# A change to a kernel

A Trainium2 kernel in raw Bass. Each change is traced through the code before it is run; then its result is given, and at the end why.

## The inputs

From the reference program:

~~~python
D_MODEL = 1024
BATCH = 1
SEQ = 256
DEPTH = 1
CHUNK = 64
N_HEADS = 8
HEAD_DIM = 64
ATTN_WIDTH = N_HEADS * HEAD_DIM
N_IDX_HEADS = 4
IDX_DIM = 64
TOPK_MAX = 256
Q_BLOCK = 128
POOL_WINDOWS = (2, 4, 8, 16)
N_POOL_GROUPS = 4
POOL_WIDTH = 512
POOL_GROUP = POOL_WIDTH // N_POOL_GROUPS
N_BRANCHES = 2
PEER_HEADS = 8
PEER_QDIM = 128
PEER_HALF = PEER_QDIM // 2
N_KEYS = 128
N_EXPERTS = N_KEYS * N_KEYS
PEER_TOPK = 16
TOKEN_BLOCK = 128
EPS = 1e-6
IN_SIZES = (ATTN_WIDTH, HEAD_DIM, HEAD_DIM, N_IDX_HEADS * IDX_DIM, IDX_DIM, N_IDX_HEADS, POOL_WIDTH, N_BRANCHES * D_MODEL)
IN_WIDTH = sum(IN_SIZES)
D_RNN = 1344
RNN_BLOCKS = 16
RNN_BLOCK_W = D_RNN // RNN_BLOCKS
RNN_CONV_W = 4
LRU_C = 8.0
N_HEADS_2 = 16
N_KV = 4
GROUP = N_HEADS_2 // N_KV
CMP_LEN = 32
CMP_STRIDE = 16
CMP_HIDDEN = 128
SEL_LEN = 64
N_SELECT = 16
WINDOW = 512
Q_BLOCK_2 = 64
D_FF = 3 * D_MODEL
FFN_CONV_W = 3
NEG = -1e30
FORCE = 1e6
_drawn_inputs = setup_inputs
def setup_inputs(seed=0):
    out = dict(first_inputs(seed))
    for name, value in second_inputs(seed + 1).items():
        if name != "x":
            out[name + "_2"] = value
    return out
def setup_inputs(seed=0):
    import zlib
    import numpy as np
    out = dict(_drawn_inputs(seed))
    spreads = {}
    factors = {'g_norm1': 2.867,
     'g_q': 8.0,
     'g_k': 8.0,
     'g_ik': 4.374,
     'norm1_g_2': 6.183,
     'rg_b_a_2': 25.105,
     'rg_b_x_2': 8.0,
     'q_norm_g_2': 8.0,
     'k_cmp_norm_g_2': 46.894,
     'k_slc_norm_g_2': 8.0,
     'k_win_norm_g_2': 8.0,
     'cmp_pe_k_2': 8.0,
     'cmp_pe_v_2': 22.74,
     'norm2_g_2': 13.347,
     'ffn_conv_b_2': 13.43,
     'rnn_conv_b_2': 3.92}
    for name, (base, spread) in spreads.items():
        noise = np.random.default_rng([zlib.crc32(name.encode()), seed]).standard_normal(out[name].shape)
        drawn = base * np.exp(spread * noise) if base else spread * noise
        out[name] = jnp.asarray(drawn.astype(out[name].dtype))
    for name, factor in factors.items():
        out[name] = (out[name] * factor).astype(out[name].dtype)
    return out
~~~

## The kernel

This version passes the check below. Parts that the changes do not touch are left out, as marked.

~~~python
from contextlib import ExitStack
import numpy as np
import concourse.bass as bass
from concourse import mybir
from concourse.alu_op_type import AluOpType as ALU
ACT = mybir.ActivationFunctionType
F32 = mybir.dt.float32
F32R = mybir.dt.float32r
U32 = mybir.dt.uint32
AX_X = mybir.AxisListType.X
P = 128
S = 256
T = S // P
D = 1024
KC = D // P
NB = 512
BLK = KC * NB
QUARTERS = 4
QUARTER = BLK // QUARTERS
RING = 4
EPS = 1e-6
HD = 64
# ... lines 23 to 41 left out
TW = 3 * RW // 2
RT_N = -(-RN // TW)
RG_N = -(-RB // 3)
GATES = 48
H2, KV = 16, 4
KC2, VC2, KS2, VS2, KW2, VW2, MR2, MA2 = 1024, 1280, 1536, 1792, 2048, 2304, 2560, 3584
# ... lines 48 to 62 left out
NCOL = _at
# ... lines 64 to 87 left out
SPLIT = [NAME_AT[b].rstrip("0123456789") in ("in", "pq", "u", "v", "rx", "ry", "z", "ro", "ao", "oo", "fg", "fv",
# ... lines 89 to 91 left out
def build_program(nc, a, out):
    ctx = ExitStack()
    with ctx:
        names = {}
        def sem(name):
            if name not in names:
                names[name] = ctx.enter_context(nc.semaphore(name))
            return names[name]
        def sb(name, shape, dt=F32):
            return ctx.enter_context(nc.sbuf_tensor(name, shape, dt))
# ... lines 102 to 106 left out
        region = sb("region", [P, NK * S])
        ring = sb("ring", [P, RING, QUARTER])
        high = sb("high", [P, RING, QUARTER], F32R)
        low = sb("low", [P, RING, QUARTER], F32R)
        X = sb("X", [P, T, D])
        hTh = sb("hTh", [P, KC, S], F32R)
        hTl = sb("hTl", [P, KC, S], F32R)
        ident = sb("ident", [P, P])
        identr = sb("identr", [P, P], F32R)
        iota = sb("iota", [P, P])
        ones = sb("ones", [P, P])
        cols = sb("cols", [P, NCOL])
        onehot = sb("onehot", [P, 3, 2, NB], F32R)
        gate_rest = sb("gate_rest", [P, S])
        adaT = sb("adaT", [P, 48])
# ... lines 122 to 127 stand in the diff
            return cols[0:n, o:o + 1]
        def carve(start):
            at = [start]
            def take(*shape):
                n = int(np.prod(shape))
                v = region[:, at[0]:at[0] + n]
                at[0] += n
                assert at[0] <= NK * S, at[0]
                if len(shape) == 2:
                    v = v.rearrange("p (a b) -> p a b", a=shape[0])
                if len(shape) == 3:
                    v = v.rearrange("p (a b c) -> p a b c", a=shape[0], b=shape[1])
                if len(shape) == 4:
                    v = v.rearrange("p (a b c d) -> p a b c d", a=shape[0], b=shape[1], c=shape[2])
                return v
            return take
        take = carve(0)
        acc = take(2, NB)
        gate1 = take(D)
        XN1 = take(T, D)
        Z = take(T, Z1B * NB)
        N1 = take(T, D)
# ... lines 150 to 153 left out
        brow = take(D)
# ... lines 155 to 172 left out
        take = carve(80 * S)
# ... lines 174 to 192 left out
        take = carve(0)
        Z2 = take(T, Z2W)
        C2 = take(704)
        NSG = take(T, 48)
        XN2 = take(T, D)
# ... lines 198 to 200 left out
        at_rt = T * Z2W + 704 + T * 48 + T * D + S + 2 * RT_N * S
        RT = take(RT_N, S)
        IT = take(RT_N, S)
        GATE_ROWS = slice(96, 96 + GATES // 2)
        GATE_IN = XN2.rearrange("p t d -> p (t d)")[:, 0:2 * S].rearrange("p (k s) -> p k s", k=2)
        M2 = XN2
        N2 = take(T, D)
        QT2 = take(KC, S)
        KT2 = take(KC, S)
        st2 = take(3, 48)
        HID = take(2, P)
# ... lines 212 to 214 left out
        cst = take(4, 32)
        PEB = take(2)
        asm2 = take(3, 3, 4)
        trir = onehot[:, 0, 0, 0:P]
        take = carve(at_rt)
        CT2 = take(2, KV + 1, S)
        LB2 = take(3, 2, NB)
        take = carve(at_rt + 2 * RT_N * S + T * D)
        SQ2 = take(T, 1536)
        PZ = N2
        PZT = CT2.rearrange("p a g s -> p (a g s)")[:, 0:KC * S].rearrange("p (c s) -> p c s", c=KC)
        PT2 = XC.rearrange("p b s -> p (b s)")[:, 0:2 * 4 * S].rearrange("p (u e k) -> p u e k", u=2, e=2)
        take = carve(0)
        GV = take(FT, S)
        CG = take(4, S)
        CV = take(4, S)
# ... lines 231 to 250 left out
        def wait_used(eng, name, q=QUARTERS - 1):
            b = quarter_no(name, q)
            if SPLIT[b]:
                eng.wait_ge(multiplied[b % RING], nth_split(b))
            else:
                eng.wait_ge(left[b % RING], b // RING + 1)
# ... lines 257 to 263 left out
        def product(pe, out_, stat, mov, start, stop, **kw):
            if not isinstance(stat, Pair):
                return pe.matmul(out_, stat, mov, start=start, stop=stop, **kw)
            (sh, sl), (mh, ml) = tuple(stat), tuple(mov)
            pe.matmul(out_, sh, mh, start=start, stop=False, **kw)
# ... lines 269 to 275 stand in the diff
        def kept_by(tag, n):
            return sum(KEPT.get(other, 0) for other in TURNS[:TURNS.index(tag)]) + n
        NORMS = ("n1", "n2", "n3", "n4")
        HALVES = {"n1": ((0, 0), (0, 1), (1, 0), (1, 1)), "n2": ((0, 0), (1, 0), (0, 1), (1, 1)),
                  "n3": ((0, 0), (0, 1), (1, 0), (1, 1)), "n4": ((0, 0), (1, 0), (0, 1), (1, 1))}
# ... lines 281 to 291 left out
        ROOT_ORDER = (slice(8, RT_N), slice(0, 4), slice(4, 8))
# ... lines 293 to 311 left out
        def units2():
            for t in range(T):
                for hp in range(H2 // 2):
                    g = 2 * hp // (H2 // KV)
                    yield dict(t=t, n=(t + 1) * P, hp=hp,
                               q=[QT2[lo:lo + HD, hp, t * P:(t + 1) * P] for lo in (0, HD)],
                               k=[KT2[lo:lo + HD, g:2 * KV:KV, 0:(t + 1) * P] for lo in (0, HD)],
                               v=[[[Z2[:, j, vo + g * HD:vo + (g + 1) * HD] for j in range(t + 1)]
# ... lines 320 to 328 left out
        def _(sp_):
# ... lines 330 to 334 left out
            sp_.dma_start(cols[:, :], a["cols"]).then_inc(small, 16)
            sp_.dma_start(ident[:, :], a["consts"][:, 0:P]).then_inc(small, 16)
# ... lines 337 to 348 left out
            for t in range(T):
                for half in range(2):
                    sp_.wait_ge(sem("result_ready"), 2 * t + half + 1)
                    cs = slice(half * NB, (half + 1) * NB)
                    sp_.dma_start(out[t * P:(t + 1) * P, cs], X[:, t, cs]).then_inc(sem("x_moved"), 16)
            sp_.wait_ge(sem("x_moved"), 16 * 4)
# ... lines 355 to 363 stand in the diff
                    if c % 2:
                        last.then_inc(sem("turned"), 1)
            def ada(j):
# ... lines 367 to 381 left out
            def token_major(name, src, bank, per=2, rows=P, first=True, last=True, inner=NB, c0=0, norm=None,
                            bank_done=None, quarters=range(QUARTERS), mixed=False):
                for h in quarters[:-2] if bank_done else quarters:
                    wait_quarter(name, h)
                    if norm:
                        pe.wait_ge(sem("norm_split"), nth_norm(norm, KC // 2, (per * h + per + 1) // 2))
                    if mixed:
                        pe.wait_ge(sem("mixed_split"), h + 1)
                    w = slot(name, h, inner)
                    for t in range(T):
                        for o in range(inner // NB):
                            for i in range(per):
                                c = c0 + per * h + i
                                ins = product(pe, PS[:, bank(t, o), :], src[0:rows, c, t * P:(t + 1) * P],
                                              w[0:rows, i, o * NB:(o + 1) * NB],
                                              start=first and h == 0 and i == 0,
                                              stop=last and h == QUARTERS - 1 and i == per - 1)
                    free_slot(name, h, ins)
                if not bank_done:
                    return
                pair = (QUARTERS - 2, QUARTERS - 1)
                for h in pair:
                    wait_quarter(name, h)
                outs = [(t, o) for t in range(T) for o in range(inner // NB)]
                for t, o in outs:
                    for h in pair:
                        for i in range(per):
                            c = c0 + per * h + i
                            ins = product(pe, PS[:, bank(t, o), :], src[0:rows, c, t * P:(t + 1) * P],
                                          slot(name, h, inner)[0:rows, i, o * NB:(o + 1) * NB], start=False,
                                          stop=last and h == pair[1] and i == per - 1)
                        if (t, o) == outs[-1]:
                            free_slot(name, h, ins)
                    if (t, o) != outs[-1]:
                        ins.then_inc(sem(bank_done), 1)
# ... lines 417 to 430 left out
            def attention(tag):
                units, nb, LB, PT, asm = ATTN[tag]
                n = len(units)
                def logits(u):
# ... lines 435 to 440 left out
                    for e in range(2):
                        if tag == "a1":
                            pe.wait_ge(sem("chosen"), x["t"] + 1)
                            dst, mask = banks[:, e, 0, :], bias1[:, x["t"], 0:x["n"]]
                        else:
                            dst = banks[:, e, :, x["n"] - P:x["n"]]
# ... lines 447 to 496 left out
            pe.wait_ge(sem("turned_kept"), kept_by("qk1", KC))
# ... lines 498 to 533 left out
            pe.wait_ge(sem("turned_kept"), kept_by("m1", KC))
# ... lines 535 to 582 left out
            def gates(g):
# ... lines 584 to 588 left out
                for j in range(4):
                    dst = PS[:, 4 + g % 2, j * P:(j + 1) * P]
# ... lines 591 to 635 left out
            transposes("n3", XN2, "norm_scaled", nth_norm("n3", T, T))
            for i in range(RT_N):
                if i >= 8:
                    pe.wait_ge(sem("conv_done"), i - 3)
                free_slot("rx", i, feature_major("rx", i, TW, PS[0:TW, x_bank(i), 0:S], norm="n3" if i == 0 else None))
            for n in range(RT_N):
# ... lines 642 to 648 left out
                for k in range(2):
                    for i, tile in enumerate(tiles):
# ... lines 651 to 660 left out
            def z2(i):
                if i < 2:
                    pe.wait_ge(sem("r_kept"), RT_N - 1 + i)
                if 1 <= i < 4:
                    pe.wait_ge(sem("rec_out"), 2 * i - 1)
# ... lines 666 to 692 stand in the diff
                w = slot("cmp", q, P)
                ls = range(q % 2 * CLEN // 4, (q % 2 + 1) * CLEN // 4)
                for l in ls:
                    last = pe.matmul(PS[:, kv, 0:(KV + 1) * NCMP], w[:, l % (CLEN // 4), :],
                                     CT2[:, kv, :, 2 * l:2 * l + CSTEP * (NCMP - 1) + 1:CSTEP],
# ... lines 698 to 700 left out
            def ro(i):
                for n in RO_PARTS[i]:
                    pe.wait_ge(sem("fours_split"), n // 4 + 1)
                    wait_quarter("ro", n)
                    w = slot("ro", n, D)
                    for t in range(T):
                        for o in range(T):
                            ins = product(pe, PS[:, 4 + 2 * t + o, :], hT[:, n % 8, t * P:(t + 1) * P],
                                          w[:, 0, o * NB:(o + 1) * NB], start=(n == 0), stop=(n == RT_N - 1))
                    free_slot("ro", n, ins)
            pe.wait_ge(sem("z2_kept"), 2 * Z2B)
# ... lines 712 to 714 left out
            pe.matmul(PS[0:HD, 0, 128:128 + HD], HID[:, 0, 0:HD], w2k, start=True, stop=True)
            pe.matmul(PS[:, 1, 128:128 + HD], HID[:, 1, :], w2v, start=True, stop=True).then_inc(sem("cmp_made"), 1)
            ro(1)
            pe.wait_ge(sem("kcmp_normed"), 1)
            pe.transpose(PS[:, 2, 0:HD], kcmp[0:HD, 1, :], ident[0:HD, 0:HD]).then_inc(sem("kcmp_turned"), 1)
            ro(2)
            pe.wait_ge(sem("kcmp_kept"), 1)
            for t in range(T):
                for h in range(H2):
                    lo, g = HD * (h % 2), h // (H2 // KV)
                    o = (t * H2 // 2 + h // 2) * 16
                    last = pe.matmul(PS[:, 3 * (h % 2), o:o + 16],
                                     QT2[lo:lo + HD, h // 2, t * P:(t + 1) * P],
# ... lines 728 to 730 left out
            transposes("pz", PZ, "cmp_probs", 1)
            pe.wait_ge(sem("turned_kept"), kept_by("pz", KC))
            pe.wait_ge(sem("rec_gated"), 4)
            cmp_values(0)
# ... lines 735 to 744 stand in the diff
                    if f >= 2:
                        pe.wait_ge(sem(f"{name}_read"), 4 * (f - 1))
                    for q in range(QUARTERS):
                        ins = feature_major(f"{name}{f}", q, P, PS[:, ffn_bank(f) + 2 * w_ + q // 2,
                                                                   (q % 2) * S:(q % 2 + 1) * S],
                                            norm="n4" if f == w_ == q == 0 else None)
                        free_slot(f"{name}{f}", q, ins)
            pe.wait_ge(sem("fv_read"), 4 * (F_B - 1))
            for i in range(6):
                pe.wait_ge(sem("gated_split"), i + 1)
                token_major(f"dn{i}", down_slot(i), lambda t, o: 4 + 2 * t + o, per=1, first=(i == 0), last=(i == 5),
                            inner=D, bank_done="down_done" if i == 5 else None)
        @block.scalar
        def _(act):
            steps = [0]
            def link(ins):
                steps[0] += 1
                ins.then_inc(sem("act_step"), 1)
                act.wait_ge(sem("act_step"), steps[0])
# ... lines 764 to 770 left out
            def ahead(name, q=QUARTERS - 1, n=RING - 1):
                while rounding[0] <= min(quarter_no(name, q) + n, N_QUARTERS - 1):
                    if SPLIT[rounding[0]]:
                        round_quarter(rounding[0])
                    rounding[0] += 1
            def wait_product(name, q=QUARTERS - 1):
                ahead(name, q)
                wait_used(act, name, q)
            def sumsq(tag, XN, ready=None):
                act.activation(tiny[:, 12:13], ones[:, 0:1], ACT.Sqrt)
                for n, (t, half) in enumerate(HALVES[tag]):
                    if ready:
                        act.wait_ge(sem(ready), n + 1)
# ... lines 784 to 787 left out
                act.activation(tiny[:, 4:4 + T], tiny[:, 2:2 + T], ACT.Sqrt).then_inc(sem("norm_root"), 1)
                act.wait_ge(sem("norm_inverse"), nth_norm(tag, 1, 1))
                act.activation(XN[:, 0, :], X[:, 0, :], ACT.Copy, scale=tiny[:, 6:7]).then_inc(sem("norm_scaled"), 1)
            def split_high(tag, scale=None):
                for c in range(0, KC, 2):
                    if scale:
                        act.wait_ge(sem("turned"), turned_by(tag, c // 2 + 1))
# ... lines 795 to 800 left out
            def keep_turned(tag, dst, scale=None, shift=None):
                for c in range(KC // 2):
                    act.wait_ge(sem("turned"), turned_by(tag, c // 2 + 1))
                    kw = {}
                    if scale:
                        kw["scale"] = scale(c)
                    if shift:
                        kw["bias"] = shift(c)
                    act.activation(dst[:, c, :], PS[:, c // 2, (c % 2) * S:(c % 2 + 1) * S],
                                   ACT.Identity if kw else ACT.Copy, **kw).then_inc(sem("turned_kept"), 1)
            def attention(tag):
                units, nb, LB, PT, asm = ATTN[tag]
                n = len(units)
                def exps(u):
# ... lines 815 to 819 left out
                    for e in range(2):
                        for r in range(nb):
                            i = nb * e + r
                            act.activation(rows[:, e, r, :], banks[:, e, r, :], ACT.Exp,
                                           bias=asm[:, 0, u % 3, i:i + 1],
# ... lines 825 to 839 left out
            def keep_out2(t):
                act.wait_ge(sem("a2_values"), (t + 1) * H2 // 2)
                for i in range(2):
                    act.activation(hTh[:, 4 * i:4 * i + 4, t * P:(t + 1) * P],
# ... lines 844 to 849 stand in the diff
            act.wait_ge(sem("ada_kept"), 1)
            later = sem("later_loaded")
            act.dma_start(band, a["band"].rearrange("p (t g s) -> p t g s", t=T, g=4)).then_inc(later, 16)
            act.dma_start(wpool, a["wpool"].rearrange("p (g d) -> p g d", g=4)).then_inc(later, 16)
# ... lines 854 to 856 left out
            split_high("n1")
# ... lines 858 to 868 left out
            ahead("in2", 1)
            act.wait_ge(sem("qk1_meansq"), 2)
            act.activation(st1[:, 1, :], st1[:, 0, :], ACT.Sqrt).then_inc(sem("qk1_root"), 1)
            z1(2)
            ahead("in3", 0)
            keep_turned("qk1", NT1, lambda c: col("gain1", c))
            z1(3)
            ahead("in4", 0)
# ... lines 877 to 883 left out
            ahead("in5", 1)
# ... lines 885 to 890 left out
            for g in range(4):
                act.activation(poolT[:, g, :], PS[:, g // 2, (g % 2) * S:(g % 2 + 1) * S], ACT.Copy,
                               scale=col("spool", g)).then_inc(sem("pool_kept"), 1)
# ... lines 894 to 994 left out
            for n in range(RT_N):
# ... lines 996 to 1000 left out
                act.activation(RT[0:TW, n, :], PS[0:TW, 4 + n % 4, 0:S], ACT.Sigmoid,
                               bias=col("ba", n, TW)).then_inc(sem("rgate_kept"), 1)
                act.activation(IT[0:TW, n, :], PS[0:TW, 4 + n % 4, S:2 * S], ACT.Sigmoid,
                               bias=col("bx", n, TW)).then_inc(sem("rgate_kept"), 1)
# ... lines 1005 to 1007 left out
            def decay(n):
                act.activation(decay_at(n), RT[0:TW, n, :], ACT.Exp,
                               scale=sp[0:TW, 6, n:n + 1]).then_inc(sem("decay_exp"), 1)
            def root(n):
                act.wait_ge(sem("decay_exp"), TILE_ORDER.index(n) + 1)
                act.activation(RT[0:TW, n, :], RT[0:TW, n, :], ACT.Tanh,
                               scale=sp[0:TW, 7, n:n + 1]).then_inc(sem("tanh_done"), 1)
            def tiles(b, j):
                return b[0:TW, j, :].rearrange("p b s -> p (b s)")
            for i in range(RT_N):
                wait_product("ry", i)
                act.activation(RGT[0:TW, i, :], PS[0:TW, y_bank(i), 0:S], ACT.Copy).then_inc(sem("r_kept"), 1)
                if i == RT_N - 1:
                    act.activation(GATE_IN[GATE_ROWS, 1, :], PS[GATE_ROWS, y_bank(i), 0:S],
                                   ACT.Copy).then_inc(sem("gates_kept"), 1)
# ... lines 1023 to 1028 left out
                else:
# ... lines 1030 to 1032 left out
                    act.activation(tiles(XC, ROOT_ORDER[j]), tiles(RT, ROOT_ORDER[j]),
                                   ACT.Sqrt).then_inc(sem("root_tanh"), 1)
            for j in range(3):
                ahead("z0", j)
# ... lines 1037 to 1039 left out
            def z2(i):
                wait_product(f"z{i}")
                for t in range(T):
                    act.activation(Z2[:, t, i * NB:(i + 1) * NB], PS[:, z_bank(i, t), :],
                                   ACT.Copy).then_inc(sem("z2_kept"), 1)
            z2(0)
            z2(1)
            def squares(o, src, n, blocks):
# ... lines 1048 to 1076 stand in the diff
                act.activation(Z2[:, t, MR2:MR2 + 2 * D], Z2[:, t, MR2:MR2 + 2 * D],
                               ACT.Sigmoid).then_inc(sem("sig2"), 1)
            act.wait_ge(sem("gates_kept"), 3)
            act.activation(NSG[:, :, :], NSG[:, :, :], ACT.Sigmoid).then_inc(sem("gates_kept"), 1)
            wait_product("cmp")
            act.wait_ge(sem("pe_bias"), 1)
            hk = HID[:, 0, 0:HD].rearrange("p (g i) -> p g i", g=KV)[:, :, 0:NCMP]
            act.activation(hk, PS[:, 0, 0:KV * NCMP].rearrange("p (g i) -> p g i", g=KV), ACT.Gelu_apprx_tanh,
                           bias=PEB[:, 0:1]).then_inc(sem("hidden_kept"), 1)
            for dup in range(2):
                hv = HID[:, 1, dup * HD:(dup + 1) * HD].rearrange("p (g i) -> p g i", g=KV)[:, :, 0:NCMP]
                act.activation(hv, PS[:, 1, 0:KV * NCMP].rearrange("p (g i) -> p g i", g=KV), ACT.Gelu_apprx_tanh,
                               bias=PEB[:, 1:2]).then_inc(sem("hidden_kept"), 1)
            ahead("ro", 3)
            act.wait_ge(sem("kcmp_meansq"), 1)
            act.activation(cst[0:HD, 1, 0:1], cst[0:HD, 0, 0:1], ACT.Sqrt).then_inc(sem("kcmp_root"), 1)
            ahead("ro", RT_N - 1, n=0)
# ... lines 1094 to 1096 left out
            keep_turned("pz", PZT)
            ahead("ao0", 0)
            attention("a2")
            keep_out2(1)
            for half in range(2):
                for q in range(QUARTERS):
                    ahead(f"ao{half}", q)
            for c in range(0, KC, 2):
                act.wait_ge(sem("turned"), turned_by("m2", c // 2 + 1))
                act.activation(hTh[:, c:c + 2, :], PS[:, c // 2, :].rearrange("p (c s) -> p c s", c=2),
                               ACT.Copy).then_inc(sem("mixed_rounded"), 1)
            for half in range(2):
                for q in range(QUARTERS - half):
                    ahead(f"oo{half}", q)
            sumsq("n4", XN4, "x3_ready")
            split_high("n4", lambda c: col("n2", c))
# ... lines 1113 to 1136 left out
        def _(dve):
            steps = [0]
            def link(ins):
                steps[0] += 1
                ins.then_inc(sem("dve_step"), 1)
                dve.wait_ge(sem("dve_step"), steps[0])
            def scaled(tag, XN):
# ... lines 1144 to 1148 left out
                dve.reciprocal(tiny[:, 6:6 + T], tiny[:, 4:4 + T]).then_inc(sem("norm_inverse"), 1)
                dve.wait_ge(sem("norm_inverse"), nth_norm(tag, 1, 1))
                dve.tensor_scalar(XN[:, 1, :], X[:, 1, :], tiny[:, 7:8], None, ALU.mult).then_inc(sem("norm_scaled"), 1)
            def split_low(tag, scale, shift=None):
                def shifted(c):
                    dve.wait_ge(sem("turned"), turned_by(tag, c // 2 + 1))
# ... lines 1155 to 1181 left out
            def keep_turned(tag, dst, scale=None, shift=None):
                for c in range(KC // 2, KC):
                    dve.wait_ge(sem("turned"), turned_by(tag, c // 2 + 1))
                    src = PS[:, c // 2, (c % 2) * S:(c % 2 + 1) * S]
                    if scale and shift:
                        ins = dve.tensor_scalar(dst[:, c, :], src, scale(c), shift(c), ALU.mult, ALU.add)
                    elif scale:
                        ins = dve.tensor_scalar(dst[:, c, :], src, scale(c), None, ALU.mult)
                    else:
                        ins = dve.tensor_copy(dst[:, c, :], src)
                    ins.then_inc(sem("turned_kept"), 1)
            def attention(tag):
                units, nb, LB, PT, asm = ATTN[tag]
                n = len(units)
                def largest(u):
                    x = units[u]
                    dve.wait_ge(sem(f"{tag}_logits"), u + 1)
                    dve.tensor_reduce(asm[:, 0, u % 3, :].rearrange("p (e r) -> p e r", e=2), logit_banks(u, x, nb),
                                      AX_X, ALU.max, negate=True).then_inc(sem(f"{tag}_negmax"), 1)
                def norm(u):
                    x = units[u]
                    rows, scale = pair_rows(LB, u % 3, x, nb), asm[:, 2, u % 3, :]
# ... lines 1204 to 1212 left out
                    dve.tensor_tensor(rows, rows, bc(s4, ax, x["n"]), ALU.mult).then_inc(sem(f"{tag}_norm"), 1)
# ... lines 1214 to 1229 left out
            def keep_out2(t):
                for i in range(2):
                    dve.wait_ge(sem("attn2_rounded"), 2 * t + i + 1)
                    cs, qs = slice(4 * i, 4 * i + 4), slice(t * P, (t + 1) * P)
                    dve.tensor_tensor(hTl[:, cs, qs], PS[:, 6 + i, :].rearrange("p (c q) -> p c q", c=4),
                                      hTh[:, cs, qs].bitcast(F32), ALU.subtract).then_inc(sem("attn2_split"), 1)
            def bc(ap, axis, n):
                v = ap.unsqueeze(axis)
                shape = list(v.shape)
                shape[axis] = n
                return v.broadcast_to(shape)
            def ada(j):
                if j in (2, 3):
                    dve.wait_ge(sem("ada_summed"), j - 1)
                for q in range(QUARTERS):
# ... lines 1245 to 1248 left out
                    for c in range(2):
                        if q == c == 0:
                            ins = dve.tensor_scalar(ada_acc(j), w[:, 0, :], col("cT", 0), None, ALU.mult)
                        else:
                            ins = dve.scalar_tensor_tensor(ada_acc(j), w[:, c, :], col("cT", 2 * q + c),
                                                           ada_acc(j), ALU.mult, ALU.add)
                        if c == 0:
                            link(ins)
# ... lines 1257 to 1262 stand in the diff
            dve.tensor_tensor(s[0], lam, s[2], ALU.max).then_inc(sem("lam_abs"), 1)
            scaled("n1", XN1)
            ada(0)
            dve.wait_ge(sem("lam_exp"), 1)
            link(dve.tensor_scalar(s[3], s[1], 2.0, None, ALU.add))
            link(dve.reciprocal(s[4], s[3]))
# ... lines 1269 to 1282 left out
            link(dve.tensor_tensor(adaT[:, 0:16], PS[:, 7, 0:16], cols[:, COL["bada"][0]:COL["bada"][0] + 16], ALU.add))
            dve.scalar_tensor_tensor(adaT[:, 8:16], adaT[:, 8:16], 1.0, cols[:, COL["g1"][0]:COL["g1"][0] + 8],
                                     ALU.add, ALU.mult).then_inc(sem("ada_kept"), 1)
            dve.wait_ge(sem("ada_kept"), 1)
            split_low("n1", lambda c: adaT[:, 8 + c:9 + c], lambda c: adaT[:, c:c + 1])
            ada(6)
            dve.wait_ge(sem("sq1"), 2 * T)
            link(dve.tensor_reduce(st1[:, 2, :], sq1.rearrange("p t (h d) -> p (t h) d", d=HD), AX_X, ALU.add))
            sums, means = (st1[:, i, :].rearrange("p (t h) -> p t h", t=T) for i in (2, 0))
            dve.tensor_scalar(means[:, :, 0:H1], sums[:, :, 0:H1], 1.0, HD * EPS, ALU.mult,
                              ALU.add).then_inc(sem("qk1_meansq"), 1)
            dve.tensor_scalar(means[:, :, H1:], sums[:, :, H1:], 1.0 / HD, EPS, ALU.mult,
                              ALU.add).then_inc(sem("qk1_meansq"), 1)
            dve.wait_ge(sem("qk1_root"), 1)
            link(dve.reciprocal(st1[:, 2, :], st1[:, 1, :]))
# ... lines 1298 to 1310 left out
            for t in range(T):
                n = (t + 1) * P
                dve.wait_ge(sem("index_relu"), 2 * (t + 1))
                for h in range(HI):
                    src = PS[:, 2 * t + h % 2, (h // 2) * S:(h // 2) * S + n]
                    weight = Z[:, t, IW1 + h:IW1 + h + 1]
# ... lines 1317 to 1346 left out
            for t in range(T):
                for half in range(2):
                    o = half * NB
                    res = PS[:, 2 * t + half, :]
# ... lines 1351 to 1366 left out
            for half in range(2):
                wait_used(dve, f"out{half}")
                for t in range(T):
                    o = half * NB
                    res = PS[:, 4 + 2 * t + half, :]
# ... lines 1372 to 1476 left out
            for t in range(T):
                for half in range(2):
# ... lines 1479 to 1483 left out
                    res = PS[:, 4 + 2 * t + half, :]
# ... lines 1485 to 1490 left out
            for n in range(RT_N):
                wait_used(dve, "rx", n)
                src = PS[0:TW, x_bank(n), :]
                if n == RT_N - 1:
                    dve.tensor_copy(GATE_IN[GATE_ROWS, 0, :],
                                    PS[GATE_ROWS, x_bank(n), 0:S]).then_inc(sem("gates_kept"), 1)
                link(dve.tensor_scalar(XC[0:TW, n, :], src[:, 0:S], col("cw", 3 * RT_N + n, TW), col("cb", n, TW),
                                       ALU.mult, ALU.add))
                for k in (1, 2, 3):
                    ins = dve.scalar_tensor_tensor(XC[0:TW, n, k:S], src[:, 0:S - k],
                                                   col("cw", (3 - k) * RT_N + n, TW), XC[0:TW, n, k:S],
# ... lines 1502 to 1508 left out
            for j in range(3):
                ts = slice(4 * j, min(4 * j + 4, RT_N))
# ... lines 1511 to 1529 left out
            pairs = [slice(2 * p, 2 * p + 2) for p in PAIR_ORDER]
# ... lines 1531 to 1533 left out
            for p in (3, 4):
                lengths(pairs[p])
            for p in (1, 2, 3, 4):
                recurrent_out(pairs[p])
# ... lines 1538 to 1586 stand in the diff
            link(dve.tensor_copy(kcmp[0:HD, 0, 0:HD], PS[0:HD, 0, 128:128 + HD]))
            link(dve.tensor_copy(vcmp, PS[:, 1, 128:128 + HD]))
            link(dve.tensor_tensor(kcmp[0:HD, 0, HD:P], kcmp[0:HD, 0, 0:HD], kcmp[0:HD, 0, 0:HD], ALU.mult))
            link(dve.tensor_reduce(cst[0:HD, 0, 1:2], kcmp[0:HD, 0, HD:P], AX_X, ALU.add))
            dve.tensor_scalar(cst[0:HD, 0, 0:1], cst[0:HD, 0, 1:2], 1.0 / HD, EPS, ALU.mult,
                              ALU.add).then_inc(sem("kcmp_meansq"), 1)
            dve.wait_ge(sem("kcmp_root"), 1)
            link(dve.reciprocal(cst[0:HD, 0, 2:3], cst[0:HD, 1, 0:1]))
# ... lines 1595 to 1598 left out
            dve.tensor_scalar(kcmp[:, 2, 0:HD], PS[:, 2, 0:HD], col("gainkc"), None,
# ... lines 1600 to 1602 left out
            for t in range(T):
                l3 = LC[:, t, :].rearrange("p (h i) -> p h i", h=H2)
                for e in range(2):
                    p3 = PS[:, 3 * e, t * P:(t + 1) * P].rearrange("p (h i) -> p h i", h=H2 // 2)
                    link(dve.tensor_tensor(l3[:, e:H2:2, :], p3, bc(cneg[:, t, :], 1, H2 // 2), ALU.add))
# ... lines 1608 to 1614 stand in the diff
            for t in range(T):
                l3 = LC[:, t, :].rearrange("p (h i) -> p h i", h=H2)
                link(dve.tensor_reduce(cst[:, 2, t * 16:(t + 1) * 16], l3, AX_X, ALU.add))
                link(dve.reciprocal(cst[:, 3, t * 16:(t + 1) * 16], cst[:, 2, t * 16:(t + 1) * 16]))
                link(dve.tensor_tensor(cst[:, 3, t * 16:(t + 1) * 16], cst[:, 3, t * 16:(t + 1) * 16],
                                       NSG[:, t, 0:48:3], ALU.mult))
                link(dve.tensor_tensor(l3, l3, bc(c01[:, t, :], 1, H2), ALU.mult))
                link(dve.tensor_tensor(l3, l3, bc(cst[:, 3, t * 16:(t + 1) * 16], 2, 16), ALU.mult))
                pz = PZ[:, t, :].rearrange("p (h k) -> p h k", h=H2)
                for g in range(KV):
                    link(dve.tensor_copy(pz[:, 4 * g:4 * g + 4, 16 * g:16 * g + 16], l3[:, 4 * g:4 * g + 4, :]))
# ... lines 1626 to 1628 left out
            dve.wait_ge(sem("turned"), turned_by("n3", KC // 2))
            for t in range(T):
                for half in range(2):
                    o = half * NB
                    dve.tensor_tensor(M2[:, t, o:o + NB], PS[:, 4 + 2 * t + half, :], Z2[:, t, MR2 + o:MR2 + o + NB],
                                      ALU.mult).then_inc(sem("rec_gated"), 1)
            dve.tensor_copy(trir, causal[:, 0, 0:P])
# ... lines 1636 to 1646 stand in the diff
            for c in range(0, KC, 2):
                dve.wait_ge(sem("mixed_rounded"), c // 2 + 1)
# ... lines 1649 to 1656 stand in the diff
            scaled("n4", XN4)
            split_low("n4", lambda c: col("n2", c))
            def split_gated(i):
                high_, low_ = tuple(down_slot(i))
# ... lines 1661 to 1663 left out
            for f in range(F_B):
                for w, (name, buf) in enumerate((("fg", CG), ("fv", CV))):
                    for q in range(4):
# ... lines 1667 to 1672 left out
                        link(dve.tensor_scalar(buf[:, q, :], src, col("ffw", 2 * 2 * FT + i), col("ffb", i),
                                               ALU.mult, ALU.add))
                        link(dve.scalar_tensor_tensor(buf[:, q, 1:S], src[:, 0:S - 1], col("ffw", 2 * FT + i),
                                                      buf[:, q, 1:S], ALU.mult, ALU.add))
                        dve.scalar_tensor_tensor(buf[:, q, 2:S], src[:, 0:S - 2], col("ffw", i), buf[:, q, 2:S],
# ... lines 1678 to 1713 left out
def lay_out(v):
    f = np.float32
    def kblocks(w, cuts):
        k = w.shape[0] // P
        w3 = w.reshape(k, P, w.shape[1])
        res = []
# ... lines 1720 to 1750 left out
    for k, half in enumerate(("rx", "ry")):
# ... lines 1752 to 1787 left out
    cols = np.zeros((P, NCOL), f)
# ... lines 1789 to 1847 left out
~~~

## The check

Each version is built for the chip and then run in the instruction-level simulator with its race detector on. The run must end, and the outputs must be finite and agree with the reference within bounds. A version can fail by a data race, a semaphore race, a deadlock, NaN or inf, wrong values, a read of memory that it has not written, or a refusal by the build. The simulator fills memory that was never written with NaN and refuses most reads of bytes that still belong to an earlier tile.

## Change 1, to the kernel above

~~~diff
--- before.py
+++ after.py
@@ -122,6 +122,7 @@
         sp = sb("sp", [P, 8, RT_N])
         tiny = sb("tiny", [P, 64])
         gate2 = sb("gate2", [P, D])
+        eps = sb("eps", [P, 2])
         PS = ctx.enter_context(nc.psum_tensor("PS", [P, 8, NB], F32))
         def col(name, i=0, n=P):
             o = COL[name][0] + i
@@ -269,7 +270,7 @@
             pe.matmul(out_, sh, ml, start=False, stop=False, **kw)
             return pe.matmul(out_, sl, mh, start=False, stop=stop, **kw)
         hT = Pair((hTh[:, :, :], hTl[:, :, :]))
-        TURNS = ("n1", "qk1", "m1", "n2", "n3", "q2", "k2", "c2", "pz", "m2", "n4")
+        TURNS = ("n1", "qk1", "m1", "n2", "n3", "q2", "c2", "k2", "pz", "m2", "n4")
         def turned_by(tag, n):
             return KC // 2 * TURNS.index(tag) + n
         KEPT = {"qk1": KC, "m1": KC, "q2": KC, "k2": KC, "c2": 2 * KC, "pz": KC}
@@ -355,9 +356,11 @@
         SMALL_ALL, LATER_ALL = 16 * 4, 16 * 5
         @block.tensor
         def _(pe):
-            def transposes(tag, src, ready, n_ready):
-                pe.wait_ge(sem(ready), n_ready)
+            def transposes(tag, src, ready, n_ready, first_half=None):
+                pe.wait_ge(sem(ready), first_half or n_ready)
                 for c in range(KC):
+                    if first_half and c == KC // 2:
+                        pe.wait_ge(sem(ready), n_ready)
                     for t in range(T):
                         last = pe.transpose(PS[:, c // 2, (c % 2) * S + t * P:(c % 2) * S + (t + 1) * P],
                                             src[:, t, c * P:(c + 1) * P], ident[:, :])
@@ -666,27 +669,29 @@
                 if i >= 4:
                     pe.wait_ge(sem("z2_kept"), 2 * (i - 1))
                 token_major(f"z{i}", hT, lambda t, o: z_bank(i, t))
-            for i in range(6):
-                z2(i)
-                if i == 1:
-                    pe.wait_ge(sem("gates_kept"), 2)
-                    pe.wait_ge(sem("z2_kept"), 2)
-                    for t in range(T):
-                        for k in range(2):
-                            last = pe.transpose(PS[:, 2, (2 * t + k) * 32:(2 * t + k) * 32 + GATES // 2],
-                                                GATE_IN[GATE_ROWS, k, t * P:(t + 1) * P],
-                                                ident[GATE_ROWS, GATE_ROWS])
-                    last.then_inc(sem("gates_turned"), 1)
+            z2(0)
+            z2(1)
+            pe.wait_ge(sem("gates_kept"), 2)
+            pe.wait_ge(sem("z2_kept"), 2)
+            for t in range(T):
+                for k in range(2):
+                    last = pe.transpose(PS[:, 2, (2 * t + k) * 32:(2 * t + k) * 32 + GATES // 2],
+                                        GATE_IN[GATE_ROWS, k, t * P:(t + 1) * P], ident[GATE_ROWS, GATE_ROWS])
+            last.then_inc(sem("gates_turned"), 1)
+            z2(2)
+            z2(3)
             pe.wait_ge(sem("gates_kept"), 3)
             transposes("q2", N2, "n2_filled", 1)
+            z2(4)
+            z2(5)
+            pe.wait_ge(sem("turned_kept"), kept_by("q2", KC))
+            transposes("c2", N2, "n2_filled", 2)
             z2(6)
-            pe.wait_ge(sem("turned_kept"), kept_by("q2", KC))
-            transposes("k2", N2, "n2_filled", 2)
             z2(7)
+            pe.wait_ge(sem("turned_kept"), kept_by("c2", 2 * KC))
+            transposes("k2", N2, "n2_filled", 3)
+            z2(8)
             pe.wait_ge(sem("turned_kept"), kept_by("k2", KC))
-            transposes("c2", N2, "n2_filled", 3)
-            z2(8)
-            pe.wait_ge(sem("turned_kept"), kept_by("c2", 2 * KC))
             for q in range(QUARTERS):
                 kv = q // 2
                 wait_loaded(pe, "cmp", q)
@@ -735,10 +740,12 @@
             attention("a2")
             pe.wait_ge(sem("attn2_split"), 4)
             for half in range(2):
-                token_major(f"ao{half}", hT, lambda t, o, half=half: 2 * t + half)
-            transposes("m2", M2, "m2_ready", 4)
+                token_major(f"ao{half}", hT, lambda t, o, half=half: 4 + 2 * t + half,
+                            bank_done="ao_done" if half else None)
+            transposes("m2", M2, "m2_ready", 4, first_half=2)
             for half in range(2):
-                token_major(f"oo{half}", hT, lambda t, o, half=half: 4 + 2 * t + half, mixed=(half == 0))
+                token_major(f"oo{half}", hT, lambda t, o, half=half: 4 + 2 * t + half, mixed=(half == 0),
+                            bank_done="oo_done" if half else None)
             transposes("n4", XN4, "norm_scaled", nth_norm("n4", T, T))
             for f in range(F_B):
                 for w_, name in enumerate(("fg", "fv")):
@@ -844,6 +851,7 @@
                                    PS[:, 6 + i, :].rearrange("p (c q) -> p c q", c=4),
                                    ACT.Copy).then_inc(sem("attn2_rounded"), 1)
             act.wait_ge(sem("small_loaded"), SMALL_ALL)
+            act.wait_ge(sem("eps_set"), 1)
             sumsq("n1", XN1)
             act.wait_ge(sem("lam_abs"), 1)
             act.activation(sp[0:TW, 1, :], sp[0:TW, 0, :], ACT.Exp, scale=-1.0).then_inc(sem("lam_exp"), 1)
@@ -1048,29 +1056,35 @@
                 act.wait_ge(sem("z2_kept"), 2 * blocks)
                 for t in range(T):
                     act.activation(SQ2[:, t, o:o + n], Z2[:, t, src:src + n], ACT.Square).then_inc(sem("sq2"), 1)
+            def root2(heads, ready, scale, bias):
+                act.wait_ge(sem(ready), 1)
+                act.activation(st2[:, 1, :].rearrange("p (t h) -> p t h", t=T)[:, :, heads],
+                               st2[:, 2, :].rearrange("p (t h) -> p t h", t=T)[:, :, heads], ACT.Sqrt, scale=scale,
+                               bias=eps[:, bias:bias + 1]).then_inc(sem("qk2_root"), 1)
+            squares(0, 0, 1024, 2)
             z2(2)
             act.wait_ge(sem("gates_turned"), 1)
             act.activation(NSG.rearrange("p t (k n) -> p (t k) n", k=2),
                            PS[:, 2, 0:128].rearrange("p (u n) -> p u n", u=4)[:, :, 0:GATES // 2],
                            ACT.Copy).then_inc(sem("gates_kept"), 1)
-            squares(0, 0, 1024, 2)
+            ahead("z3", 0)
+            root2(slice(0, H2), "q2_summed", 1.0, 1)
             z2(3)
+            keep_turned("q2", QT2, lambda c: col("gainq"))
             z2(4)
             squares(1024, KS2, 256, 4)
             squares(1280, KW2, 256, 5)
-            ahead("z5", 1)
-            act.wait_ge(sem("qk2_meansq"), 2)
-            act.activation(st2[:, 1, :], st2[:, 0, :], ACT.Sqrt).then_inc(sem("qk2_root"), 1)
             z2(5)
-            keep_turned("q2", QT2, lambda c: col("gainq"))
-            z2(6)
-            keep_turned("k2", KT2, lambda c: col("gainks"))
-            z2(7)
             for c in range(KC // 2):
                 act.wait_ge(sem("turned"), turned_by("c2", c // 2 + 1))
                 src = PS[:, c // 2, (c % 2) * S:(c % 2 + 1) * S]
                 act.activation(CT2[0:HD, c // KV, c % KV, :], src[0:HD, :], ACT.Copy).then_inc(sem("turned_kept"), 1)
                 act.activation(CT2[HD:P, c // KV, c % KV, 0:S - 1], src[HD:P, 1:S], ACT.Copy).then_inc(sem("turned_kept"), 1)
+            ahead("z6", 0)
+            root2(slice(H2, H2 + 2 * KV), "k2_summed", 1.0 / HD, 0)
+            z2(6)
+            z2(7)
+            keep_turned("k2", KT2, lambda c: col("gainks"))
             z2(8)
             act.wait_ge(sem("z2_kept"), 2 * Z2B)
             for t in range(T):
@@ -1257,6 +1271,8 @@
                     free_slot(f"ada{j}", q, ins)
             dve.wait_ge(sem("small_loaded"), SMALL_ALL)
             dve.tensor_copy(identr[:, :], ident[:, :])
+            dve.memset(eps[:, 0:1], EPS)
+            dve.memset(eps[:, 1:2], HD * EPS).then_inc(sem("eps_set"), 1)
             lam = cols[0:TW, COL["lam"][0]:COL["lam"][0] + RT_N]
             s = [sp[0:TW, i, :] for i in range(8)]
             link(dve.tensor_scalar(s[2], lam, -1.0, None, ALU.mult))
@@ -1538,49 +1554,58 @@
             lengths(slice(RT_N - 1, RT_N))
             recurrent_out(slice(RT_N - 1, RT_N))
             dve.wait_ge(sem("rec_out"), 6)
-            dve.wait_ge(sem("sq2"), 3 * T)
-            link(dve.tensor_reduce(st2[:, 2, :], SQ2.rearrange("p t (h d) -> p (t h) d", d=HD), AX_X, ALU.add))
-            sums, means = (st2[:, i, :].rearrange("p (t h) -> p t h", t=T) for i in (2, 0))
-            dve.tensor_scalar(means[:, :, 0:H2], sums[:, :, 0:H2], 1.0, HD * EPS, ALU.mult,
-                              ALU.add).then_inc(sem("qk2_meansq"), 1)
-            dve.tensor_scalar(means[:, :, H2:], sums[:, :, H2:], 1.0 / HD, EPS, ALU.mult,
-                              ALU.add).then_inc(sem("qk2_meansq"), 1)
-            dve.wait_ge(sem("qk2_root"), 1)
-            link(dve.reciprocal(st2[:, 2, :], st2[:, 1, :]))
-            for t in range(T):
-                link(dve.tensor_tensor(N2[:, t, :].rearrange("p (h d) -> p h d", d=HD),
-                                       Z2[:, t, 0:D].rearrange("p (h d) -> p h d", d=HD),
-                                       bc(st2[:, 2, 24 * t:24 * t + 16], 2, HD), ALU.mult))
-            dve.memset(PEB[:, :], 0.0).then_inc(sem("n2_filled"), 1)
-            keep_turned("q2", QT2, lambda c: col("gainq"))
-            for t in range(T):
-                for w, o in enumerate((KS2, KW2)):
+            sums2, inverse2 = (st2[:, i, :].rearrange("p (t h) -> p t h", t=T) for i in (2, 0))
+            roots2 = st2[:, 1, :].rearrange("p (t h) -> p t h", t=T)
+            def summed2(heads, done):
+                for t in range(T):
+                    ins = dve.tensor_reduce(sums2[:, t, heads], SQ2[:, t, heads.start * HD:heads.stop * HD].rearrange(
+                        "p (h d) -> p h d", d=HD), AX_X, ALU.add)
+                ins.then_inc(sem(done), 1)
+            def doubled2(w, o, weight=None):
+                for t in range(T):
                     for dup in range(2):
                         dst = N2[:, t, w * 512:(w + 1) * 512].rearrange("p (g e d) -> p g e d", g=KV, e=2)[:, :, dup, :]
-                        link(dve.tensor_tensor(dst, Z2[:, t, o:o + 256].rearrange("p (g d) -> p g d", g=KV),
-                                               bc(st2[:, 2, 24 * t + 16 + 4 * w:24 * t + 20 + 4 * w], 2, HD), ALU.mult))
-            dve.memset(PEB[:, :], 0.0).then_inc(sem("n2_filled"), 1)
-            keep_turned("k2", KT2, lambda c: col("gainkw"))
-            for t in range(T):
-                for w, o in enumerate((KC2, VC2)):
-                    for dup in range(2):
-                        dst = N2[:, t, w * 512:(w + 1) * 512].rearrange("p (g e d) -> p g e d", g=KV, e=2)[:, :, dup, :]
-                        link(dve.tensor_copy(dst, Z2[:, t, o:o + 256].rearrange("p (g d) -> p g d", g=KV)))
-            link(dve.memset(CT2[:, :, KV, :], 0.0))
+                        src = Z2[:, t, o:o + 256].rearrange("p (g d) -> p g d", g=KV)
+                        if weight is None:
+                            ins = dve.tensor_copy(dst, src)
+                        else:
+                            ins = dve.tensor_tensor(dst, src, bc(weight[:, t, :], 2, HD), ALU.mult)
+                return ins
+            dve.wait_ge(sem("sq2"), T)
+            summed2(slice(0, H2), "q2_summed")
+            dve.wait_ge(sem("qk2_root"), 1)
+            link(dve.reciprocal(inverse2[:, :, 0:H2], roots2[:, :, 0:H2]))
+            for t in range(T):
+                ins = dve.tensor_tensor(N2[:, t, :].rearrange("p (h d) -> p h d", d=HD),
+                                        Z2[:, t, 0:D].rearrange("p (h d) -> p h d", d=HD),
+                                        bc(inverse2[:, t, 0:H2], 2, HD), ALU.mult)
+            ins.then_inc(sem("n2_filled"), 1)
+            keep_turned("q2", QT2, lambda c: col("gainq"))
+            dve.memset(HID[:, :, :], 0.0)
+            dve.memset(CT2[:, :, KV, :], 0.0).then_inc(sem("ct2_cleared"), 1)
+            dve.wait_ge(sem("z2_kept"), 2 * 3)
+            doubled2(0, KC2)
+            doubled2(1, VC2).then_inc(sem("n2_filled"), 1)
+            dve.wait_ge(sem("ct2_cleared"), 1)
             for kv, name in enumerate(("pek", "pev")):
                 o, n = COL[name]
-                link(dve.tensor_copy(CT2[:, kv, KV, 0:2 * n:2], cols[:, o:o + n]))
-            dve.memset(HID[:, :, :], 0.0).then_inc(sem("n2_filled"), 1)
+                dve.tensor_copy(CT2[:, kv, KV, 0:2 * n:2], cols[:, o:o + n])
+            dve.wait_ge(sem("sq2"), 3 * T)
+            summed2(slice(H2, H2 + 2 * KV), "k2_summed")
             for c in range(KC // 2, KC):
                 dve.wait_ge(sem("turned"), turned_by("c2", c // 2 + 1))
                 src = PS[:, c // 2, (c % 2) * S:(c % 2 + 1) * S]
                 dve.tensor_copy(CT2[0:HD, c // KV, c % KV, :], src[0:HD, :]).then_inc(sem("turned_kept"), 1)
                 dve.tensor_copy(CT2[HD:P, c // KV, c % KV, 0:S - 1], src[HD:P, 1:S]).then_inc(sem("turned_kept"), 1)
+            dve.wait_ge(sem("qk2_root"), 2)
+            link(dve.reciprocal(inverse2[:, :, H2:], roots2[:, :, H2:]))
+            doubled2(0, KS2, inverse2[:, :, H2:H2 + KV])
+            doubled2(1, KW2, inverse2[:, :, H2 + KV:]).then_inc(sem("n2_filled"), 1)
+            keep_turned("k2", KT2, lambda c: col("gainkw"))
             wait_used(dve, f"z{Z2B - 1}")
             for i in range(2):
                 split_fours(i)
             wait_used(dve, "cmp")
-            dve.wait_ge(sem("n2_filled"), 3)
             dve.tensor_copy(PEB[:, :], PS[:, 0:2, KV * NCMP:KV * NCMP + 1].rearrange("p a b -> p (a b)")).then_inc(sem("pe_bias"), 1)
             split_fours(2)
             dve.wait_ge(sem("cmp_made"), 1)
@@ -1608,7 +1633,7 @@
                 link(dve.tensor_reduce(cst[:, 2, t * 16:(t + 1) * 16], l3, AX_X, ALU.max))
                 link(dve.tensor_tensor(l3, l3, bc(cst[:, 2, t * 16:(t + 1) * 16], 2, 16), ALU.subtract))
             dve.memset(cst[:, 1, :], 0.0).then_inc(sem("cmp_less_max"), 1)
-            dve.wait_ge(sem("turned"), turned_by("c2", KC // 2))
+            dve.wait_ge(sem("turned"), turned_by("k2", KC // 2))
             link(dve.memset(PZ, 0.0))
             dve.wait_ge(sem("cmp_exp"), 1)
             dve.wait_ge(sem("gates_kept"), 4)
@@ -1636,11 +1661,14 @@
             keep_turned("pz", PZT)
             attention("a2")
             keep_out2(1)
-            wait_used(dve, "ao1")
-            for t in range(T):
-                for half in range(2):
+            for half in range(2):
+                for t in range(T):
+                    if half and not t:
+                        dve.wait_ge(sem("ao_done"), 1)
+                    else:
+                        wait_used(dve, f"ao{half}")
                     o = half * NB
-                    res = PS[:, 2 * t + half, :]
+                    res = PS[:, 4 + 2 * t + half, :]
                     link(dve.tensor_tensor(res, res, Z2[:, t, MA2 + o:MA2 + o + NB], ALU.mult))
                     dve.tensor_tensor(M2[:, t, o:o + NB], M2[:, t, o:o + NB], res,
                                       ALU.add).then_inc(sem("m2_ready"), 1)
@@ -1649,8 +1677,11 @@
                 dve.tensor_tensor(hTl[:, c:c + 2, :], PS[:, c // 2, :].rearrange("p (c s) -> p c s", c=2),
                                   hTh[:, c:c + 2, :].bitcast(F32), ALU.subtract).then_inc(sem("mixed_split"), 1)
             for half in range(2):
-                wait_used(dve, f"oo{half}")
                 for t in range(T):
+                    if half and not t:
+                        dve.wait_ge(sem("oo_done"), 1)
+                    else:
+                        wait_used(dve, f"oo{half}")
                     xs = X[:, t, half * NB:(half + 1) * NB]
                     dve.tensor_tensor(xs, xs, PS[:, 4 + 2 * t + half, :], ALU.add).then_inc(sem("x3_ready"), 1)
             dve.wait_ge(sem("x3_ready"), 4)
~~~

### Trace

1. Hunks in order.
- `eps`, a new [P, 2] SBUF buffer.
- `TURNS` puts "c2" before "k2".
- `transposes` gains `first_half`.
- The PE loop over z blocks is unrolled. q2 is turned after z3, c2 after z5 and k2 after z7.
- ao moves to banks 4 to 7 with `ao_done`; m2 uses `first_half=2`; oo uses `oo_done`.
- ACT waits on `eps_set`.
- ACT interleaves `squares`, `root2`, `keep_turned` and the z blocks (SQ2, st2, QT2, KT2, CT2).
- DVE sets `eps`.
- DVE sums q and k separately, fills N2 in the order q, c, k, and uses `q2_summed`, `k2_summed` and `ct2_cleared`.
- The PZ clear waits on the k2 turns.
- DVE takes ao and oo results per half.

2. Is `eps` written before it is read? DVE does `dve.memset(eps[:, 1:2], HD * EPS).then_inc(sem("eps_set"), 1)` after the memset of column 0. ACT runs `act.wait_ge(sem("eps_set"), 1)` before any `root2`. The Trainium skill's ScalarE page allows a [128,1] pointer bias. The growth is 8 bytes per partition. Closed.

3. Do the turn counts agree with the new order? PE turns q2, c2, k2, which matches `TURNS`. KEPT adds q2 8, c2 16, k2 8. PE waits `kept_by("q2", KC)` before c2, `kept_by("c2", 2 * KC)` before k2 and `kept_by("k2", KC)` before cmp. ACT and DVE both keep in the order q2, c2, k2. Counts agree.

4. Is there a cycle of waits?
- ACT squares q once `z2_kept` is 4, keeps z2 and the gates, then waits `q2_summed`.
- DVE reaches it with `sq2` at 2, then waits `qk2_root` 1, then fills N2 (`n2_filled` 1).
- PE needs `gates_kept` 3, given before ACT's `root2`.
- DVE then waits `z2_kept` 6 for KC2 and VC2. These are columns 1024 to 1535, all in block 2, so 6 covers them.
- `sq2` 6 comes from ACT after z4, which needs only PE's z4.
- `k2_summed` precedes DVE's wait for the c2 turns, so ACT's second root follows.
No cycle appears.

5. N2 reuse: DVE refills N2 for c2 after its own `keep_turned("q2", ...)`, whose last wait is `turned_by("q2", 4)`, so PE has read all of N2. The k2 fill follows the wait for the c2 turns. Closed.

6. CT2 lies over RT at `at_rt`. Its first writer is DVE, after `rec_out` 6, and ACT's c2 copies follow `n2_filled` 2. The pe columns are written before `n2_filled` 3, which PE waits for before cmp. Closed on the printed lines.

7. Where is SQ2? `take = carve(at_rt + 2 * RT_N * S + T * D)` followed by `SQ2 = take(T, 1536)`. In the first carve the order is RT (RT_N*S), IT (RT_N*S), N2 (T*D), QT2 (KC*S = 2048), KT2 (8*256 = 2048). `at_rt` is the sum of everything before RT: T*Z2W, 704, T*48, T*D, and S + 2*RT_N*S for the three lines left out. So SQ2 begins exactly at QT2. In words relative to that start, QT2 is 0 to 2047 and KT2 is 2048 to 4095. SQ2 token half 0 is 0 to 1535 and half 1 is 1536 to 3071.

8. Is that sharing still separated in time? Before the change, all squares were made and DVE reduced them (`sq2` at 3*T) before any `keep_turned("q2", QT2, ...)`. Now ACT runs `keep_turned("q2", QT2, ...)`, `z2(4)`, `squares(1024, KS2, 256, 4)`, `squares(1280, KW2, 256, 5)`. For t = 0, `SQ2[:, 0, 1024:1280]` is words 1024 to 1279, which is `QT2[:, 4, :]`. `SQ2[:, 0, 1280:1536]` is words 1280 to 1535, which is `QT2[:, 5, :]`. For t = 1, words 2560 to 3071 are `KT2[:, 2:4, :]`, not yet filled.

9. Who writes QT2 chunks 4 and 5? DVE's `keep_turned` runs `for c in range(KC // 2, KC)`, waits `turned_by("q2", 3)` and writes `dst[:, 4, :]` and `dst[:, 5, :]`. Is there an edge to ACT's squares? ACT's `squares(1024, ...)` waits `z2_kept` 8 and the next one 10.

10. The count 10 raises a correction to step 4: `squares(1280, KW2, 256, 5)` follows `z2(4)`, which brings `z2_kept` to 2*5 = 10, and 8 was reached by z3. Both waits are satisfied by ACT's own increments, so step 4's conclusion stands and no DVE edge enters.

11. Could an edge come through PE? ACT's `z2(4)` waits for PE's z4. PE runs `transposes("q2", ...)`, then `z2(4)`, whose printed waits are `z2_kept` 6 and the quarters. `pe.wait_ge(sem("turned_kept"), kept_by("q2", KC))` stands only after `z2(5)`. The body of `wait_quarter` is left out, but the printed DVE lines between the N2 fill and these keeps do no ring splitting. ACT's last tie to DVE here is through `n2_filled` 1, before DVE's QT2 writes. Nothing orders the two writes.

12. The other side is also open. If the squares land first, DVE's QT2 writes replace them, and `summed2(slice(H2, ...))` adds q values as squares for half 0. If they land second, chunks 4 and 5 of QT2 hold squares when `units2` and the compressed logits read `QT2[lo:lo + HD, hp, ...]`. So no order of the two writers gives right values, and q heads 8 to 11 or the k norms are spoiled.

13. Did the earlier squares collide too? `squares(0, 0, 1024, 2)` writes words 0 to 1023 and 1536 to 2559. DVE reads them for `q2_summed`, and ACT's and DVE's keeps come after that reduction. Closed.

14. Tail: ao0 goes to banks 4 and 6, ao1 to 5 and 7, after `attn2_split` 4 frees banks 6 and 7. `ao_done` 1 marks (t 0) finished in bank 5, and `wait_used` covers t 1. `m2_ready` 2 means columns 0 to 511 of both tokens, which is what chunks 0 to 3 need. oo0 starts only after `mixed_split`, whose chain follows DVE's reads of banks 4 to 7. `x3_ready` keeps its half-then-token order. Closed.

15. Ranking: the one fault is SQ2 columns 1024 to 1535 of token half 0 lying over QT2 chunks 4 and 5, written by ACT and DVE with no semaphore between them. It exists on every schedule. Wrong values would also follow, but the race detector meets the unordered pair of writes first, so a data race is expected.

Verdict before the run: it fails with a data race (chance of passing: 4 in 100).

### Result

The version failed with a data race.

~~~text
RaceCondition: Single-core race (core 0)
WRITE(region) without proper synchronization with prior op WRITE(region) which is DVE instruction #1134, but this WRITE is only synchronized with DVE instructions through #1133.
Prior Instruction I-11599 : DVE TensorScalarPtr wait:S[turned]>=23 out=[dt.float32@region_set+26656:[[32768, 128], [1, 256]]] in=[dt.float32@PS_set+1024:[[4096, 128], [1, 256]], dt.float32@cols_set+100:[[416, 128], [1, 1]]] op0=AluOpType.mult reverse0=False op1=AluOpType.bypass reverse1=False apply_transpose=False is_tensor_scalar_addr=False is_scalar_tensor_tensor=False is_tensor_tensor_scan=False negate_second_output=False  update:S[turned_kept]++1
Current Instruction I-8940 : ACT Activation wait:S[z2_kept]>=8 out=[dt.float32@region_set+26656:[[32768, 128], [1, 256]]] in=[dt.float32@region_set+1536:[[32768, 128], [1, 256]], 0, 1, 0] func=ActivationFunctionType.Square  update:S[sq2]++1
~~~

## Trying a fix

Steps 7 to 9 found it: ACT's Square at `z2_kept` 8 and DVE's `keep_turned("q2", ...)` instruction #1134 both write `region_set+26656`, `QT2[:, 4, :]`. The k squares need words free until `k2_summed`; the last four chunks of `KT2` are.

~~~diff
--- before.py
+++ after.py
@@ -223,4 +223,7 @@
         take = carve(at_rt + 2 * RT_N * S + T * D)
         SQ2 = take(T, 1536)
+        SK2 = take(T, NB)
+        def squares2(t, lo, hi):
+            return SQ2[:, t, lo:hi] if hi <= D else SK2[:, t, lo - D:hi - D]
         PZ = N2
         PZT = CT2.rearrange("p a g s -> p (a g s)")[:, 0:KC * S].rearrange("p (c s) -> p c s", c=KC)
@@ -1056,5 +1059,5 @@
                 act.wait_ge(sem("z2_kept"), 2 * blocks)
                 for t in range(T):
-                    act.activation(SQ2[:, t, o:o + n], Z2[:, t, src:src + n], ACT.Square).then_inc(sem("sq2"), 1)
+                    act.activation(squares2(t, o, o + n), Z2[:, t, src:src + n], ACT.Square).then_inc(sem("sq2"), 1)
             def root2(heads, ready, scale, bias):
                 act.wait_ge(sem(ready), 1)
@@ -1559,5 +1562,5 @@
             def summed2(heads, done):
                 for t in range(T):
-                    ins = dve.tensor_reduce(sums2[:, t, heads], SQ2[:, t, heads.start * HD:heads.stop * HD].rearrange(
+                    ins = dve.tensor_reduce(sums2[:, t, heads], squares2(t, heads.start * HD, heads.stop * HD).rearrange(
                         "p (h d) -> p h d", d=HD), AX_X, ALU.add)
                 ins.then_inc(sem(done), 1)
~~~

`SK2` begins 3072 words past the start of `QT2` and ends with `KT2`, so the space total holds. DVE alone writes those chunks, after its own reduction and `qk2_root` 2. ACT writes them after `q2_summed`, which follows `rec_out` 6. The q squares keep their addresses, so no earlier use is newly exposed to them. What remains is a later fault that the first hid, likely in the bank reuse around z or ao, whose bank functions are partly left out. Chance of passing: 87 in 100.

The patched version passed the check.

The pass confirms that the race detector reports no unordered pair of accesses in this run and that the values agree; the patched version was not run on a chip. It cures the fault: the k squares have words of their own until they are summed, and no wait is added. The interleaving is kept. It takes no further space: columns 1024 to 1535 of each half of `SQ2` no longer hold squares, and their words still serve as `QT2` and `KT2`. The fix rested on left-out lines for the earlier users of the words that `SK2` takes, which must be done by `rec_out` 6; the pass bears this out. The later fault that the fix expected to be hidden, in the bank reuse around z or ao, did not appear. The printed lines show no further place to mend.

## Why change 1 failed

The deciding rule comes from the message: a later write must be synchronised with another engine's prior write of the same bytes. ACT's wait counts only ACT's own increments, so it carries nothing of DVE's progress.

In the kernel before the change, DVE reduced every square (`sq2` at `3 * T`) before it filled N2 for q2, so the overlap was separated in time.

A chip would be harmed: the Trainium skill's overview says that engines run in parallel and synchronise only through semaphores. Either landing order corrupts q heads 8 to 11 or the k sums (not run).

The trace in hindsight. The verdict before the run was right. Steps 7 to 9 decided it: the shared start of `SQ2` and `QT2`, then the same words in two writers on two engines. Step 11 rested on the left-out body of `wait_quarter`, and step 7 on the left-out takes before `RT`; the message bears both out. Step 6 rested on left-out lines that tie the readers of `RT` to `rec_out` 6, and step 14 on the left-out users of banks 4 and 5. The patched version keeps both arrangements, so the checker accepts them. It also keeps the waits of step 4, whose absence of a deadlock is borne out by the pass.

To carry over. When a reordering moves the writes of one carved buffer ahead of the last use of another, compute both `carve` ranges and for each two accesses of shared words by different engines, at least one of them a write, find a chain of semaphore waits that orders them. Two writes count as such a pair.
